# A change to a kernel

A Trainium2 kernel in Tile for eight cores. Each change is traced through the code before it is run; then its result is given, and at the end why.

## The inputs

From the reference program:

~~~python
D_MODEL = 2048
BATCH = 1
SEQ = 512
DEPTH = 1
CHUNK = 64
MIX_WIDTH = D_MODEL
SSM_WIDTH = MIX_WIDTH // 2
POOL_WIDTH = MIX_WIDTH - SSM_WIDTH
SSM_GROUP = 16
SSM_GROUPS = SSM_WIDTH // SSM_GROUP
SSM_STATE = 64
POOL_WINDOWS = (2, 4, 8, 16)
POOL_GROUPS = len(POOL_WINDOWS)
POOL_GROUP = POOL_WIDTH // POOL_GROUPS
D_FF = ((8 * D_MODEL // 3 + 255) // 256) * 256
EPS = 1e-6
DT_MIN = 1e-3
DT_MAX = 1e-1
kernel_name = "hybrid_s5_multiscale_pool_block"
_drawn_inputs = setup_float32
def setup_float32(seed: int = 0) -> dict:
    key = jax.random.key(0)
    ks = jax.random.split(key, 24)
    f32 = jnp.float32
    nrm = lambda k, shape, s: jax.random.normal(k, shape, f32) * s
    gain = lambda k, shape: 1.0 + 0.02 * jax.random.normal(k, shape, f32)
    G, P, H = SSM_GROUPS, SSM_STATE, SSM_GROUP
    lam_im0 = jnp.pi * jnp.arange(P, dtype=f32)
    return {
        "x": jax.random.normal(ks[0], (BATCH, SEQ, D_MODEL), f32),
        "norm_mix": gain(ks[1], (DEPTH, D_MODEL)),
        "w_in": nrm(ks[2], (DEPTH, D_MODEL, MIX_WIDTH), D_MODEL ** -0.5),
        "lambda_re": -0.5 + 0.01 * jax.random.normal(ks[3], (DEPTH, G, P), f32),
        "lambda_im": lam_im0 + 0.01 * jax.random.normal(ks[4], (DEPTH, G, P), f32),
        "log_step": jax.random.uniform(ks[5], (DEPTH, G), f32, math.log(DT_MIN), math.log(DT_MAX)),
        "b_re": nrm(ks[6], (DEPTH, G, P, H), (2.0 * H) ** -0.5),
        "b_im": nrm(ks[7], (DEPTH, G, P, H), (2.0 * H) ** -0.5),
        "c_re": nrm(ks[8], (DEPTH, G, H, P), (2.0 * P) ** -0.5),
        "c_im": nrm(ks[9], (DEPTH, G, H, P), (2.0 * P) ** -0.5),
        "d_skip": nrm(ks[10], (DEPTH, G, H), 1.0),
        "w_glu": nrm(ks[11], (DEPTH, SSM_WIDTH, SSM_WIDTH), SSM_WIDTH ** -0.5),
        "b_glu": nrm(ks[12], (DEPTH, SSM_WIDTH), 0.01),
        "w_pool": nrm(ks[13], (DEPTH, POOL_GROUPS, POOL_GROUP, POOL_GROUP), POOL_GROUP ** -0.5),
        "b_pool": nrm(ks[14], (DEPTH, POOL_GROUPS, POOL_GROUP), 0.01),
        "pool_scale": gain(ks[15], (DEPTH, POOL_WIDTH)),
        "w_out": nrm(ks[16], (DEPTH, MIX_WIDTH, D_MODEL), MIX_WIDTH ** -0.5),
        "norm_ffn": gain(ks[17], (DEPTH, D_MODEL)),
        "w_gate": nrm(ks[18], (DEPTH, D_MODEL, D_FF), D_MODEL ** -0.5),
        "w_up": nrm(ks[19], (DEPTH, D_MODEL, D_FF), D_MODEL ** -0.5),
        "w_down": nrm(ks[20], (DEPTH, D_FF, D_MODEL), D_FF ** -0.5),
        "norm_final": gain(ks[21], (D_MODEL,)),
    }
def setup_float32(seed=0):
    import zlib
    import numpy as np
    out = dict(_drawn_inputs(seed))
    spreads = {}
    factors = {'norm_mix': 4.434,
     'lambda_re': 64.0,
     'lambda_im': 31.0,
     'log_step': 31.904,
     'b_re': 43.608,
     'b_im': 44.04,
     'c_re': 43.84,
     'c_im': 43.552,
     'b_glu': 186.409,
     'b_pool': 8.0,
     'pool_scale': 5.025,
     'norm_ffn': 12.511,
     'norm_final': 21.157}
    for name, (base, spread) in spreads.items():
        noise = np.random.default_rng([zlib.crc32(name.encode()), seed]).standard_normal(out[name].shape)
        drawn = base * np.exp(spread * noise) if base else spread * noise
        out[name] = __import__('jax').numpy.asarray(drawn.astype(out[name].dtype))
    for name, factor in factors.items():
        out[name] = (out[name] * factor).astype(out[name].dtype)
    return out
def setup_inputs():
    return {k: jnp.asarray(v).astype(jnp.bfloat16) for k, v in setup_float32(0).items()}
~~~

## The kernel

This version passes the check below. Parts that the changes do not touch are left out, as marked.

~~~python
from contextlib import ExitStack
import ml_dtypes
import numpy as np
import concourse.bass as bass
from concourse import mybir
F32 = mybir.dt.float32
BF = mybir.dt.bfloat16
ALU = mybir.AluOpType
ACT = mybir.ActivationFunctionType
AX = ("core_a", "core_b", "hbm")
NCH = 64
T = 8
L = 512
D = 2048
DFF = 704
EPS = 1e-6
TWO_PI = 6.283185307179586
C1 = 6.28125
C2 = float(np.float32(0.0019350051879882812))
C3 = TWO_PI - C1 - C2
MAGIC = 12582912.0
def input_shard_spec():
    g = (None, AX)
    return {
        "x": (None, AX, None),
        "w_out": (None, None, AX),
        "w_glu": (None, None, AX),
        "b_glu": g,
        "lambda_re": g + (None,),
        "lambda_im": g + (None,),
        "log_step": g,
        "b_re": g + (None, None),
        "b_im": g + (None, None),
        "c_re": g + (None, None),
        "c_im": g + (None, None),
        "d_skip": g + (None,),
        "norm_ffn": g,
        "w_gate": (None, None, AX),
        "w_up": (None, None, AX),
        "w_down": (None, AX, None),
    }
def _consts():
    p = np.arange(128)
    f = {}
    f["ident"] = np.eye(128)
    f["halves"] = p[:, None] % 64 == p[None, :] % 64
    f["tok"] = p[:, None] % 64 == np.arange(64)[None, :]
    f["mult"] = np.tile(np.concatenate([np.arange(8), 8.0 * np.arange(NCH), np.arange(9)]), (128, 1))
    gp = p // 64
    f["gp"] = np.stack([gp == 0, gp == 1, -1.0 * (gp == 0), -1.0 * (gp == 1)], 1)
    cg = (p // 16) % 2
    f["cg"] = np.stack([cg == 0, cg == 1], 1)
    f["sel"] = p[:, None] % 16 == np.arange(16)[None, :]
    f["zeros"] = np.zeros((128, 32))
    f["bd"] = p[:, None] // 16 == p[None, :] // 16
    f["jsum"] = p[:, None] % 32 == p[None, :] % 32
    off, cols, n = {}, [], 0
    for k, v in f.items():
        off[k] = (n, n + v.shape[1])
        n += v.shape[1]
        cols.append(v.astype(np.float32))
    fc = np.concatenate(cols, 1).astype(ml_dtypes.bfloat16)
    band = np.zeros((8, 128, 176), ml_dtypes.bfloat16)
    for r in range(8):
        w = (2, 4, 8, 16)[r // 2]
        d = np.arange(144)[None, :] - p[:, None]
        full = np.where((d >= 0) & (d < w), 1.0 / w, 0.0) - (d == 0)
        band[r, :, 0:144] = full
        cnt = np.minimum(np.arange(1, 17), w)[None, :]
        first = np.where((d[:, :16] >= 0) & (d[:, :16] < w), 1.0 / cnt, 0.0) - (d[:, :16] == 0)
        hi = first.astype(ml_dtypes.bfloat16)
        band[r, :, 144:160] = hi
        band[r, :, 160:176] = first - hi.astype(np.float64)
    return fc, off, band.reshape(1024, 176)
def kernel(tc, ins, outs):
    nc = tc.nc
    mul, add, sub = ALU.mult, ALU.add, ALU.subtract
    fc_np, off, band_np = _consts()
    fc_d = nc.inline_tensor(fc_np, name="c_bf")
    band_d = nc.inline_tensor(band_np, name="c_band")
    V, G, S, P, TE = nc.vector, nc.gpsimd, nc.sync, nc.scalar, nc.tensor
    pools = {}
    def open_pool(name, kind="sbuf", **kw):
        es = ExitStack()
        p = es.enter_context((tc.sbuf_pool if kind == "sbuf" else tc.psum_pool)(name=name, bufs=1, **kw))
# ... lines 86 to 92 stand in the diff
        pool = "sb" if name in KEEP else "pa" if name in PA else "pb" if name in PB else "pc" if name in PC else "mid" if "ps2" not in pools else "pb"
        return pools[pool].tile(shape, dt, name=name, **kw)
    sb, es_sb = open_pool("sb")
# ... lines 96 to 113 stand in the diff
    P.dma_start(out=nmx[:], in_=ins["norm_mix"][0].rearrange("(k p) -> k p", p=128))
    vec = t("vec", [12, 128], BF)
    ls = t("ls", [4, 2], BF)
# ... lines 117 to 122 stand in the diff
    S.dma_start(out=w_in[:, :, 0, :], in_=wsrc[:, :, bass.ds(pid * 128, 128)])
    S.dma_start(out=fc[:, 320:], in_=fc_d[:, 320:])
    cf = {k: fc[:, a:b] for k, (a, b) in off.items()}
    ident, sel, zeros32 = cf["ident"], cf["sel"], cf["zeros"]
    cn = [t("cnr", [128, 64], BF), t("cni", [128, 64], BF)]
    bn = [t("bnr", [128, 4, 16], BF), t("bni", [128, 4, 16], BF)]
    for i, nm in enumerate(("re", "im")):
        S.dma_start(out=bn[i][:], in_=ins["b_" + nm][0].rearrange("(q g) p h -> (g p) q h", g=2))
    for i, nm in enumerate(("re", "im")):
        S.dma_start(out=cn[i][:], in_=ins["c_" + nm][0].rearrange("g h p -> (g h) p"))
    wv_load = S.dma_start(out=w_in[:, :, 1, :], in_=wsrc[:, :, bass.ds(pid * 128 + 1024, 128)])
    band = t("band", [128, 176], BF)
    S.dma_start(out=band[:], in_=band_d[bass.ds(pid * 128, 128), :])
    vecb = t("vecb", [20, 128], BF)
    S.dma_start(out=vecb[0:8, :], in_=ins["b_pool"][0].rearrange("k (e p) -> (k e) p", p=128))
    S.dma_start(out=vecb[8:16, :], in_=ins["pool_scale"][0].rearrange("(k p) -> k p", p=128))
    S.dma_start(out=vecb[16:18, :], in_=ins["norm_ffn"][0].rearrange("(k p) -> k p", p=128))
    S.dma_start(out=vecb[18:19, :], in_=ins["b_glu"][:, :])
    S.dma_start(out=vecb[19:20, :], in_=ins["d_skip"][0].rearrange("g h -> (g h)").unsqueeze(0))
    wp = t("wp", [128, 8, 256], BF)
    S.dma_start(out=wp[:], in_=ins["w_pool"][0].rearrange("k (e p) d -> p (k e) d", p=128))
    w_out = t("w_out", [128, 16, 256], BF)
    S.dma_start(out=w_out[:, 8:16], in_=ins["w_out"][0, 1024:2048].rearrange("(k p) n -> p k n", p=128))
# ... lines 146 to 153 stand in the diff
        d = S.dma_start(out=out, in_=in_)
# ... lines 155 to 172 stand in the diff
    hT = [[t(f"hT{i}{k}", [128, 8, 256], BF) for k in range(2)] for i in range(2)]
    ho = t("ho", [128, 8, 8, 16], BF)
    st_own, st = t("st_own", [128, 4]), t("st", [128, 8, 4])
    state = {}
    def collective(shared, n):
        es = ExitStack()
        state["cc"] = es.enter_context(tc.collective(replica_groups=[list(range(8))], shared_outs=[x[:] for x in shared], sems=n))
        state["sems"] = list(state["cc"].sems)
        return es
    def send(dst, src, **kw):
        cc, sem = state["cc"], state["sems"].pop(0)
        inc = cc.remote_dma_broadcast_einops(dst, src, remote_sem=sem, **kw)
# ... lines 185 to 195 stand in the diff
    halves = t("halves", [128, 128])
    V.tensor_copy(halves[:], cf["halves"])
    V.scalar_tensor_tensor(junk[:, 512:1024], xo[:, 512:1024], 1.0, xo[:, 512:1024], mul, mul, accum_out=ssx[:, 1:2])
# ... lines 199 to 214 stand in the diff
    G.tensor_tensor(r64[:], ms[:], mhalf[:, 0:1], ALU.pow)
    xraw = t("xraw", [128, 16, 64], BF)
    xg = [t(f"xg{i}", [128, 4, 2, 64]) for i in range(2)]
    gmv = gm[:].rearrange("p (h i k) -> p i k h", h=2, i=2)
    def gained(i):
# ... lines 220 to 323 stand in the diff
        for gp in range(2):
            V.tensor_scalar(c2[:, gp], cn[i][:], gpf[:, 4 + gp:5 + gp], None, mul)
        cps = r([128, 128], BF)
        TE.transpose(cps[:], c2[:].rearrange("p g s -> p (g s)"), ident)
# ... lines 328 to 338 stand in the diff
    G.tensor_copy(rho[:], em[:, :, 8:9].unsqueeze(1).to_broadcast([128, 2, 4, NCH]))
    G.memset(rho[:, :, :, 0:1], 0.0)
    def xk(i, kk, h):
        return xT[i][:].rearrange("p R (k h t) -> p R k h t", k=4, h=2)[:, :, kk, h, :]
    order = [(i, kk, h) for i in range(2) for kk in range(4) for h in range(2)]
    u = t("u", [128, 512], BF)
    pu = h2([128, 512])
    for n, (i, kk, h) in enumerate(order):
        TE.matmul(pu[:], w_in[:, 8 * h + 4 * i + kk, 0, :], xk(i, kk, h), start=(n == 0), stop=(n == 15))
    P.copy(u[:], pu[:])
    WT = t("WT", [128, 2, 8, 128], BF)
    for i in range(2):
        wps = r([128, 8, 128], BF)
        for l in range(8):
            TE.transpose(wps[:, l, :], ZM[i][0][:, l].rearrange("p q g h -> p (q g h)"), ident)
        if i:
            P.copy(WT[:, i], wps[:])
        else:
            V.tensor_copy(WT[:, i], wps[:])
    vbp = r([128, 20], BF)
    TE.transpose(vbp[:], vecb[:], ident[0:20, 0:20])
    vB = t("vB", [128, 20])
    V.tensor_copy(vB[:], vbp[:])
    bpool, pscale, gffn, bglu, dsk = vB[:, 0:8], vB[:, 8:16], vB[:, 16:18], vB[:, 18:19], vB[:, 19:20]
    Kb = t("Kb", [128, 8, 128], BF)
    bdb = cf["bd"].unsqueeze(1).to_broadcast([128, 4, 128])
    for hf in range(2):
        kps = r([128, 4, 128])
        for l in range(4):
            for i in range(2):
                TE.matmul(kps[:, l, :], ZM[i][0][:, 4 * hf + l].rearrange("p q g h -> p (q g h)"), CT[i][:], start=(i == 0), stop=(i == 1))
        if hf == 0:
            k0 = t("k0", [128, 128])
            V.tensor_tensor(k0[:], kps[:, 0, :], cf["bd"], mul)
            V.scalar_tensor_tensor(Kb[:, 0, :], ident, dsk, k0[:], mul, add)
# ... lines 374 to 385 stand in the diff
        for R in range(8):
            TE.matmul(pv[64 * (R % 2):64 * (R % 2) + 64, R // 2, :], xk(i, kk, h)[:, R, :], w_in[:, 8 * h + 4 * i + kk, 1, :], start=(n == 0 and R < 2), stop=(n == 15), tile_position=(0, 64 * (R % 2)), skip_group_check=True)
    v_sb = t("v_sb", [128, 4, 128], BF)
    P.copy(v_sb[:], pv[:])
    cc1.close()
    es_pa.close()
    es_pc = open_pool("pc", reuse_waits="tile")[1]
    pl_own, pl = t("pl_own", [128, 512], BF), t("pl", [128, 8, 512], BF)
    g_own = t("g_own", [128, 512], BF)
    gT = [t(f"gT{i}", [128, 8, 256], BF) for i in range(2)]
    y_own = [t(f"y_own{i}", [128, 256], BF) for i in range(2)]
# ... lines 397 to 403 stand in the diff
    t1, t2 = t("t1", [128, 2, 4, NCH]), t("t2", [128, 2, 4, NCH])
    for i in range(2):
        V.tensor_tensor(t1[:, i], bri[:, i], cosc, mul)
        V.tensor_tensor(t2[:, i], bri[:, i], sinc, mul)
    zin = t("zin", [128, 2, 4, NCH])
    V.tensor_tensor(zin[:, 0], t1[:, 0], t2[:, 1], add)
    V.tensor_tensor(zin[:, 1], t1[:, 1], t2[:, 0], sub)
    z = t("z", [128, 2, 4, NCH])
    V.tensor_tensor_scan(z[:].rearrange("p i q c -> p (i q c)"), rho[:].rearrange("p i q c -> p (i q c)"), zin[:].rearrange("p i q c -> p (i q c)"), 0.0, mul, add)
    t3, t4 = t("t3", [128, 2, 4, NCH]), t("t4", [128, 2, 4, NCH])
    V.tensor_tensor(t3[:], z[:], cb, mul)
    V.tensor_tensor(t4[:], z[:], sbb, mul)
# ... lines 416 to 440 stand in the diff
        for ct in range(2):
            for dt_ in range(2):
                TE.matmul(fp[:, ct], wpT[:, k, dt_, 128 * ct:128 * ct + 128], w_out[:, 8 + 2 * k + dt_, :], start=(dt_ == 0 and ct == 0), stop=(dt_ == 1), skip_group_check=True)
        P.copy(wf[:, 2 * k:2 * k + 2], fp[:])
    bs = t("bs", [128, 8], BF)
    G.tensor_tensor(bs[:], bpool, pscale, mul)
    bp = r([128, 512])
    for kt in range(2):
        for k in range(8):
            TE.matmul(bp[:, kt:kt + 1], w_out[:, 8 + k, 128 * kt:128 * kt + 128], bs[:, k:k + 1], start=(k == 0), stop=(k == 7))
    bpo = t("bpo", [128, 2])
    V.tensor_copy(bpo[:], bp[:, 0:2])
    for tt in range(8):
        for i in range(2):
            for q in range(4):
                TE.matmul(yps[32 * q:32 * q + 32, 1:64, tt], ZM[i][1][:, tt, q].rearrange("p g h -> p (g h)"), Sx[i][:, q, 0:63], start=False, stop=(tt == 7 and i == 1), tile_position=(0, 32 * q), skip_group_check=True)
    yf = yps[:].rearrange("p c s -> p (c s)")
    for hf in range(2):
        P.activation(g_own[:, 256 * hf:256 * hf + 256], yf[:, 256 * hf:256 * hf + 256], ACT.Gelu)
        send(gT[hf][:], g_own[:, 256 * hf:256 * hf + 256], repeat=AGP)
    for hf in range(2):
        pg = r([128, 256])
        for k in range(8):
            TE.matmul(pg[:], w_glu[:, k, :], gT[hf][:, k, :], start=(k == 0), stop=(k == 7))
        sg = t(f"sg{hf}", [128, 256])
        P.activation(sg[:], pg[:], ACT.Sigmoid, bias=bglu)
        V.tensor_tensor(y_own[hf][:], sg[:], g_own[:, 256 * hf:256 * hf + 256], mul)
        send(yT[hf][:], y_own[hf][:], repeat=AGP)
    h32 = [t(f"h32{i}", [128, 2, 256]) for i in range(2)]
    sq = t("sq", [128, 2, 512], BF)
    H = [h2([128, 2, 256], name=f"H{hf}") for hf in range(2)]
    for hf in range(2):
        for kt in range(2):
            for k in range(8):
                TE.matmul(H[hf][:, kt], wf[:, k, 128 * kt:128 * kt + 128], pl[:, k, 256 * hf:256 * hf + 256], start=(k == 0 and kt == 0), stop=False, skip_group_check=True)
    for hf in range(2):
        ts_ = slice(256 * hf, 256 * hf + 256)
        for kt in range(2):
# ... lines 479 to 486 stand in the diff
    stp = r([128, 512])
    for a in range(4):
        for kt in range(2):
            TE.matmul(stp[:, a:a + 1], sq[:, kt, 128 * a:128 * a + 128], ones_bf[:], start=(kt == 0), stop=(kt == 1))
    V.tensor_copy(st_own[:], stp[:, 0:4])
    send(st[:], st_own[:], repeat=AGP)
    cc2.close()
    es_ps.close()
    es_pc.close()
# ... lines 496 to 501 stand in the diff
    wload(wd[0:64, 5], ins["w_down"][0, 640:704])
    part = [t(f"part{a}", [128, D], BF) for a in range(4)]
    recv = [t(f"recv{a}", [128, D], BF) for a in range(4)]
    yo = [t(f"yo{a}", [128, 512], BF) for a in range(4)]
    fin = [t(f"fin{a}", [128, 8, 512], BF) for a in range(4)]
    cc3 = collective([*recv, *fin], 8)
    def f(shape, dt=F32):
        return ps.tile(shape, dt, name="f", tag="f", bufs=6)
    ff = t("ff", [128, 6, 512], BF)
    rff = t("rff", [128, 512])
    def gate_up(hf, js):
        ts_ = slice(256 * hf, 256 * hf + 256)
        tiles = {j: f([128, 2, 256]) for j in js}
        for kt in range(2):
            for R in range(8):
                k = 2 * R + kt
                st_, sp_ = (kt == 0 and R == 0), (kt == 1 and R == 7)
                rhs = hT[hf][kt][:, R, :]
                for j in js:
                    for e, w in ((0, wg), (1, wu)):
                        if j == 5 and e:
                            continue
                        if j < 5:
                            TE.matmul(tiles[j][:, e], w[:, k, 128 * j:128 * j + 128], rhs, start=st_ and e == 0, stop=sp_, skip_group_check=True)
                        else:
                            TE.matmul(tiles[j][:, 0], w5[:, k, :], rhs, start=st_, stop=sp_, skip_group_check=True)
        for j in js:
            n = 128 if j < 5 else 64
            gp_ = tiles[j][0:n, 0]
            up_ = tiles[j][:, 1] if j < 5 else tiles[j][64:128, 0]
            gs = pools["pb"].tile([128, 256], F32, name="gs", bufs=3)
            us = pools["pb"].tile([128, 256], F32, name="us", bufs=3)
            sl = pools["pb"].tile([128, 256], F32, name="sl", bufs=3)
            V.tensor_tensor(gs[0:n], gp_, rff[0:n, ts_], mul)
            P.activation(sl[0:n], gs[0:n], ACT.Silu)
            V.tensor_tensor(us[0:n], up_, rff[128 - n:128, ts_], mul)
            G.tensor_tensor(ff[0:n, j, ts_], sl[0:n], us[0:n], mul)
    sts, rt = t("sts", [128, 4]), t("rt", [128, 4])
    V.tensor_reduce(sts[:], st[:].rearrange("p R a -> p a R"), mybir.AxisListType.X, add)
    V.tensor_scalar(sts[:], sts[:], 1.0 / D, EPS, mul, add)
    G.tensor_tensor(rt[:], sts[:], mhalf[:], ALU.pow)
    drt = t("drt", [128, 4, 128])
    V.tensor_tensor(drt[:], cf["ident"].unsqueeze(1).to_broadcast([128, 4, 128]), rt[:].unsqueeze(2).to_broadcast([128, 4, 128]), mul)
    rps = ps.tile([128, 512], F32, name="m", tag="m", bufs=2)
    TE.matmul(rps[:], ones[:], drt[:].rearrange("p a t -> p (a t)"), start=True, stop=True)
    V.tensor_copy(rff[:], rps[:])
    gate_up(0, (0, 1, 2))
    gate_up(0, (3, 4, 5))
    gate_up(1, (0, 1, 2))
    gate_up(1, (3, 4, 5))
    jsf = t("jsf", [128, 128])
    V.tensor_copy(jsf[:], cf["jsum"])
    yas, sss = {}, {}
    def down(a, j):
        pd = f([128, 512])
        for k in range(6):
            n = 128 if k < 5 else 64
            TE.matmul(pd[:], ff[0:n, k, 128 * a:128 * a + 128], wd[0:n, k, 512 * j:512 * j + 512], start=(k == 0), stop=(k == 5))
        if j % 2:
            P.copy(part[a][:, 512 * j:512 * j + 512], pd[:])
        else:
            V.tensor_copy(part[a][:, 512 * j:512 * j + 512], pd[:])
        if j == 3:
            send(recv[a][:], part[a][:], rearrange="R (S p) f -> S (R p) f")
    def resid(a):
        ya = yas[a] = ps.tile([128, 512], F32, name="m", tag="m", bufs=2)
        for j in range(4):
            TE.matmul(ya[32 * j:32 * j + 32, :], zeros32, ff[:, 0, :], start=True, stop=False, tile_position=(0, 32 * j), skip_group_check=True)
        for e in range(4):
            for j in range(4):
                R, kt = 2 * j + e // 2, e % 2
                TE.matmul(ya[32 * j:32 * j + 16, 128 * e:128 * e + 128], ho[:, R, 4 * kt + a, :], ident, start=False, stop=False, tile_position=(0, 32 * j), skip_group_check=True)
    def reduce(a):
        ya = yas[a]
        for j in range(4):
            TE.matmul(ya[32 * j:32 * j + 16, :], sel, recv[a][:, 512 * j:512 * j + 512], start=False, stop=True, tile_position=(0, 32 * j), skip_group_check=True)
        jk = pools["pb"].tile([128, 512], BF, name="jk", bufs=2)
        ss = sss[a] = t(f"ss{a}", [128, 1])
        P.activation(jk[:], ya[:], ACT.Square, accum_out=ss[:])
    def final(a):
        ya = yas[a]
        sp = f([128, 512])
        TE.matmul(sp[:, 0:1], jsf[:], sss[a][:], start=True, stop=True)
        mf, rf = t(f"mf{a}", [128, 1]), t(f"rf{a}", [128, 1])
        V.tensor_scalar(mf[:], sp[:, 0:1], 1.0 / D, EPS, mul, add)
        G.tensor_tensor(rf[:], mf[:], mhalf[:, 0:1], ALU.pow)
        V.scalar_tensor_tensor(yo[a][:], ya[:], rf[:], gfin[:], mul, mul)
        send(fin[a][:], yo[a][:], repeat=AGP)
        for j in range(4):
            dst = outs[0][0, 128 * a:128 * a + 128, 512 * j:512 * j + 512].rearrange("(R p) n -> p R n", p=16)
            S.dma_start(out=dst, in_=fin[a][32 * j:32 * j + 16, :, :])
# ... lines 593 to 606 left out
    manual.close()
# ... lines 608 to 610 left out
~~~

## The check

Each version is built for the chip and then run in the instruction-level simulator with its race detector on. The run must end, and the outputs must be finite and agree with the reference within bounds. A version can fail by a data race, a semaphore race, a deadlock, NaN or inf, wrong values, a read of memory that it has not written, or a refusal by the build. The simulator fills memory that was never written with NaN and refuses most reads of bytes that still belong to an earlier tile. Tile gives a tile its slot at its first write; tiles of one tag take their slots in the order in which the code first writes them, while other ready work may be reordered; a deadlock over slots is found when the kernel is built.

## Change 1, to the kernel above

~~~diff
--- before.py
+++ after.py
@@ -86,7 +86,7 @@
         pools[name] = p
         return p, es
     KEEP = set("wg wu w5 hT00 hT01 hT10 hT11 ho st_own st ff rff xr gfin fc vA vB ones mhalf ones_bf sts rt drt jsf".split())
-    PA = set("xo xT_own0 xT_own1 xT0 xT1 xg0 xg1 xraw w_in Zr0 Zi0 Zr1 Zi1 junk zm01 zm02 zm03 zm04 zm11 zm12 zm13 zm14 cnr cni bnr bni c20 c21 em chp chr chw smp smr smw vec vecb nmx".split())
+    PA = set("xo xT_own0 xT_own1 xT0 xT1 xg0 xg1 w_in Zr0 Zi0 Zr1 Zi1 junk zm01 zm02 zm03 zm04 zm11 zm12 zm13 zm14 cnr cni bnr bni c20 c21 em chp chr chw smp smr smw vec vecb nmx".split())
     PB = set("wd part0 part1 part2 part3 recv0 recv1 recv2 recv3 yo0 yo1 yo2 yo3 fin0 fin1 fin2 fin3".split())
     PC = set("pl_own pl g_own gT0 gT1 y_own0 y_own1 yT0 yT1 t1 t2 zin z t3 t4 h320 h321 hg0 hg1 hb sq sg0 sg1".split())
     def t(name, shape, dt=F32, **kw):
@@ -96,18 +96,16 @@
     mid, es_mid = open_pool("mid")
     pa, es_pa = open_pool("pa")
     manual = ExitStack()
-    manual.enter_context(tc.manual_schedule(engines={mybir.EngineType.PE, mybir.EngineType.DVE, mybir.EngineType.Activation, mybir.EngineType.Pool}))
+    manual.enter_context(tc.manual_schedule(engines={mybir.EngineType.SP, mybir.EngineType.PE, mybir.EngineType.DVE, mybir.EngineType.Activation, mybir.EngineType.Pool}))
     ones = t("ones", [128, 128])
     V.memset(ones[:], 1.0)
     mhalf = t("mhalf", [128, 4])
     V.memset(mhalf[:], -0.5)
     ones_bf = t("ones_bf", [128, 1], BF)
     V.memset(ones_bf[:], 1.0)
-    warm = t("warm", [128, 1])
-    P.activation(warm[:], ones[:, 0:1], ACT.Exp)
     xo = t("xo", [128, 1024], BF)
-    for h in range(2):
-        S.dma_start(out=xo[64 * h:64 * h + 64, :], in_=ins["x"][0, :, 1024 * h:1024 * h + 1024])
+    for h, q in ((0, S), (1, P)):
+        q.dma_start(out=xo[64 * h:64 * h + 64, :], in_=ins["x"][0, :, 1024 * h:1024 * h + 1024])
     fc = t("fc", [128, fc_np.shape[1]], BF)
     G.dma_start(out=fc[:, 0:320], in_=fc_d[:, 0:320])
     nmx = t("nmx", [16, 128], BF)
@@ -117,6 +115,8 @@
     P.dma_start(out=ls[:], in_=ins["log_step"][0].rearrange("(q g) -> q g", g=2))
     P.dma_start(out=vec[4:8, :], in_=ins["lambda_re"][0].rearrange("(q g) p -> q (g p)", g=2))
     P.dma_start(out=vec[8:12, :], in_=ins["lambda_im"][0].rearrange("(q g) p -> q (g p)", g=2))
+    warm = t("warm", [128, 1])
+    P.activation(warm[:], ones[:, 0:1], ACT.Exp)
     pid = S.partition_id()
     w_in = t("w_in", [128, 16, 2, 128], BF)
     wsrc = ins["w_in"][0].rearrange("(k p) n -> p k n", p=128)
@@ -146,8 +146,8 @@
     w_glu = t("w_glu", [128, 8, 128], BF)
     S.dma_start(out=w_glu[:], in_=ins["w_glu"][0].rearrange("(k p) n -> p k n", p=128))
     S.dma_start(out=w_out[:, 0:8], in_=ins["w_out"][0, 0:1024].rearrange("(k p) n -> p k n", p=128))
-    wg = t("wg", [128, 16, 640], BF)
-    wu = t("wu", [128, 16, 640], BF)
+    wg = t("wg", [128, 16, DFF], BF)
+    wu = t("wu", [128, 16, DFF], BF)
     w5 = t("w5", [128, 16, 128], BF)
     chain = []
     def wload(out, in_):
@@ -155,18 +155,18 @@
         if len(chain) >= 3:
             tc.add_manual_dep(d.ins, chain[-3].ins.name, mybir.DependencyInfo(mybir.DependencyClass.Sync, mybir.DependencyReason.DATA), reason="pace")
         chain.append(d)
+        return d
     def wsub(nm):
         return ins[nm][0].rearrange("(R e p) n -> p R e n", p=128, e=2)
-    for c0, c1 in ((0, 384), (384, 640)):
+    def wload_cols(c0, c1, after=None):
         for e in range(2):
             for R in range(0, 8, 2):
                 for w, nm in ((wg, "w_gate"), (wu, "w_up")):
-                    wload(w[:].rearrange("p (R e) n -> p R e n", e=2)[:, R:R + 2, e, c0:c1], wsub(nm)[:, R:R + 2, e, c0:c1])
-    for e, nm in ((0, "w_gate"), (1, "w_up")):
-        wload(w5[:, :, 64 * e:64 * e + 64], ins[nm][0].rearrange("(k p) n -> p k n", p=128)[:, :, 640:704])
-    gfin = t("gfin", [128, 512], BF)
-    for j in range(4):
-        S.dma_start(out=gfin[32 * j:32 * j + 32, :], in_=ins["norm_final"][512 * j:512 * j + 512].unsqueeze(0).to_broadcast([32, 512]))
+                    d = wload(w[:].rearrange("p (R e) n -> p R e n", e=2)[:, R:R + 2, e, c0:c1], wsub(nm)[:, R:R + 2, e, c0:c1])
+                    if after is not None:
+                        tc.add_manual_dep(d.ins, after.ins.name, mybir.DependencyInfo(mybir.DependencyClass.Sync, mybir.DependencyReason.DATA), reason="pace")
+                        after = None
+    wload_cols(0, 384)
     xT_own = [t(f"xT_own{i}", [128, 512], BF) for i in range(2)]
     xT = [t(f"xT{i}", [128, 8, 512], BF) for i in range(2)]
     xr = t("xr", [128, 8, 2, 64], BF)
@@ -185,11 +185,14 @@
         cc.wait_inc(sem, inc, acquire=[dst])
     AGP = "R p f -> S p R f"
     ps, es_ps = open_pool("ps1", "psum")
-    cc1 = collective([xT[0], xT[1], xr], 3)
+    cc1 = collective([xT[0], xT[1]], 2)
     def r(shape, dt=F32, name="r"):
         return ps.tile(shape, dt, name=name, tag="r", bufs=2)
     def h2(shape, dt=F32, name="h2"):
         return ps.tile(shape, dt, name=name, tag="h2", bufs=2)
+    gpf = t("gpf", [128, 6])
+    V.tensor_copy(gpf[:, 0:4], cf["gp"])
+    V.tensor_copy(gpf[:, 4:6], cf["cg"])
     junk = t("junk", [128, 1024], BF)
     ssx = t("ssx", [128, 2])
     P.activation(junk[:, 0:512], xo[:, 0:512], ACT.Square, accum_out=ssx[:, 0:1])
@@ -199,16 +202,19 @@
     gps = h2([128, 16], BF)
     TE.transpose(gps[:], nmx[:], ident[0:16, 0:16])
     tps = []
-    for i in range(2):
+    def flip(i):
         tp = r([128, 4, 128], BF)
         for kk in range(4):
             TE.transpose(tp[:, kk, :], xo[:, 512 * i + 128 * kk:512 * i + 128 * kk + 128], ident)
         tps.append(tp[:].rearrange("p k (h t) -> p k h t", h=2))
-    gm = t("gm", [128, 16])
-    V.tensor_copy(gm[:], gps[:])
+    flip(0)
     pss = h2([128, 512])
     TE.matmul(pss[:, 0:1], halves[:], ssx[:, 1:2], start=True, stop=False)
     TE.matmul(pss[:, 0:1], halves[:], ssx[:, 0:1], start=False, stop=True)
+    flip(1)
+    gm = t("gm", [128, 16])
+    V.tensor_copy(gm[:], gps[:])
+    V.tensor_copy(vec[0:4, :].rearrange("q (g p) -> q g p", g=2), ls[:].unsqueeze(2).to_broadcast([4, 2, 64]))
     ms = t("ms", [128, 1])
     V.tensor_scalar(ms[:], pss[:, 0:1], 1.0 / D, EPS, mul, add)
     r64 = t("r64", [128, 1])
@@ -220,104 +226,95 @@
         V.tensor_tensor(xg[i][:], tps[i], gmv[:, i].unsqueeze(3).to_broadcast([128, 4, 2, 64]), mul)
         P.copy(xraw[:].rearrange("p (h i k) t -> p i k h t", h=2, i=2)[:, i], tps[i])
     gained(0)
+    vps = r([128, 12], BF)
+    TE.transpose(vps[:], vec[:], ident[0:12, 0:12])
+    vA = t("vA", [128, 12])
+    V.tensor_copy(vA[:], vps[:])
+    lam_r, lam_i = vA[:, 4:8], vA[:, 8:12]
+    step = t("step", [128, 4])
+    P.activation(step[:], vA[:, 0:4], ACT.Exp)
+    lq, l2, inv = t("lq", [128, 4]), t("l2", [128, 4]), t("inv", [128, 4])
+    are, th = t("are", [128, 4]), t("th", [128, 4])
+    a0, _ = off["mult"]
+    em = t("em", [128, 4, 9])
+    n0, fr = t("n0", [128, 4]), t("fr", [128, 4])
+    def chain1():
+        V.tensor_tensor(lq[:], lam_r, lam_r, mul)
+        V.tensor_tensor(l2[:], lam_i, lam_i, mul)
+        V.tensor_tensor(th[:], lam_i, step[:], mul)
+        V.tensor_tensor(are[:], lam_r, step[:], mul)
+        V.tensor_scalar(n0[:], th[:], 1.0 / TWO_PI, MAGIC, mul, add)
+        V.tensor_tensor(em[:], are[:].unsqueeze(2).to_broadcast([128, 4, 9]), fc[:, a0 + 72:a0 + 81].unsqueeze(1).to_broadcast([128, 4, 9]), mul)
+        P.activation(em[:], em[:], ACT.Exp)
+        V.tensor_scalar(n0[:], n0[:], -MAGIC, None, add)
+        V.tensor_tensor(lq[:], lq[:], l2[:], add)
+        V.scalar_tensor_tensor(fr[:], n0[:], -C1, th[:], mul, add)
+        V.reciprocal(inv[:], lq[:])
+        V.scalar_tensor_tensor(fr[:], n0[:], -C2, fr[:], mul, add)
+    def trig(E_, nm, n, mcol, mid=None):
+        fl, rn, w = (t(nm + x, [128, 2, 4, n]) for x in "prw")
+        E_.scalar_tensor_tensor(fl[:, 0], fr[:].unsqueeze(2).to_broadcast([128, 4, n]), 1.0 / TWO_PI, fc[:, mcol:mcol + n].unsqueeze(1).to_broadcast([128, 4, n]), mul, mul)
+        E_.tensor_scalar(fl[:, 1], fl[:, 0], 0.25, None, add)
+        E_.tensor_scalar(rn[:], fl[:], MAGIC, -MAGIC, add, add)
+        E_.tensor_tensor(w[:], fl[:], rn[:], sub)
+        o = t(nm + "o", [128, 2, 4, n])
+        P.activation(o[:], w[:], ACT.Sin, scale=6.283185)
+        return o
     dr = t("dr", [128, 64])
     V.tensor_scalar(dr[:], cf["tok"], r64[:], 0.5, mul, mul)
+    chain1()
     prx = h2([128, 512])
     TE.matmul(prx[:, 0:64], ones[:], dr[:], start=True, stop=True)
     rbc = prx[:, 0:64].unsqueeze(1).to_broadcast([128, 8, 64])
-    V.tensor_copy(vec[0:4, :].rearrange("q (g p) -> q g p", g=2), ls[:].unsqueeze(2).to_broadcast([4, 2, 64]))
     for i in range(2):
         if i:
             gained(1)
         xs = V.tensor_tensor(xT_own[i][:].rearrange("p (k t) -> p k t", t=64), xg[i][:].rearrange("p k h t -> p (k h) t"), rbc, mul)
         send(xT[i][:], xT_own[i][:], repeat=AGP)
-    send(xr[:], xraw[:].rearrange("d (S m) t -> d S m t", m=2), rearrange="R d S m t -> S d R m t")
     tc.add_manual_dep(wv_load.ins, xs.ins.name, mybir.DependencyInfo(mybir.DependencyClass.Sync, mybir.DependencyReason.DATA), reason="pace")
-    vps = r([128, 12], BF)
-    TE.transpose(vps[:], vec[:], ident[0:12, 0:12])
-    vA = t("vA", [128, 12])
-    V.tensor_copy(vA[:], vps[:])
-    lam_r, lam_i = vA[:, 4:8], vA[:, 8:12]
     wsc = h2([128, 512])
     for _ in range(8):
         TE.matmul(wsc[:], ident, xo[:, 0:512], start=True, stop=True)
-    step = t("step", [128, 4])
-    P.activation(step[:], vA[:, 0:4], ACT.Exp)
-    are, th = t("are", [128, 4]), t("th", [128, 4])
-    V.tensor_tensor(are[:], lam_r, step[:], mul)
-    V.tensor_tensor(th[:], lam_i, step[:], mul)
-    a0, _ = off["mult"]
-    em = t("em", [128, 4, 9])
-    V.tensor_tensor(em[:], are[:].unsqueeze(2).to_broadcast([128, 4, 9]), fc[:, a0 + 72:a0 + 81].unsqueeze(1).to_broadcast([128, 4, 9]), mul)
-    P.activation(em[:], em[:], ACT.Exp)
-    n0 = t("n0", [128, 4])
-    V.tensor_scalar(n0[:], th[:], 1.0 / TWO_PI, None, mul)
-    V.tensor_scalar(n0[:], n0[:], MAGIC, None, add)
-    V.tensor_scalar(n0[:], n0[:], -MAGIC, None, add)
-    fr = t("fr", [128, 4])
-    V.scalar_tensor_tensor(fr[:], n0[:], -C1, th[:], mul, add)
-    V.scalar_tensor_tensor(fr[:], n0[:], -C2, fr[:], mul, add)
-    V.scalar_tensor_tensor(fr[:], n0[:], -C3, fr[:], mul, add)
-    V.tensor_scalar(fr[:], fr[:], 1.0 / TWO_PI, None, mul)
-    def trig(E_, nm, n, mcol):
-        fl, rn, w = (t(nm + x, [128, 2, 4, n]) for x in "prw")
-        E_.tensor_tensor(fl[:, 0], fr[:].unsqueeze(2).to_broadcast([128, 4, n]), fc[:, mcol:mcol + n].unsqueeze(1).to_broadcast([128, 4, n]), mul)
-        E_.tensor_scalar(fl[:, 1], fl[:, 0], 0.25, None, add)
-        E_.tensor_scalar(rn[:], fl[:], MAGIC, None, add)
-        E_.tensor_scalar(rn[:], rn[:], -MAGIC, None, add)
-        E_.tensor_tensor(w[:], fl[:], rn[:], sub)
-        E_.tensor_scalar(w[:], w[:], 0.5, -0.5, ALU.min, ALU.max)
-        o = t(nm + "o", [128, 2, 4, n])
-        P.activation(o[:], w[:], ACT.Sin, scale=6.283185)
-        return o
     scs = trig(V, "sm", 8, a0)
     pr, pi = t("pr", [128, 4, 8]), t("pi", [128, 4, 8])
     V.tensor_tensor(pr[:], em[:, :, 0:8], scs[:, 1], mul)
     V.tensor_tensor(pi[:], em[:, :, 0:8], scs[:, 0], mul)
     M = [t("Mr", [128, 4, 2]), t("Mi", [128, 4, 2])]
-    q1, q2, inv = t("q1", [128, 4]), t("q2", [128, 4]), t("inv", [128, 4])
     nr = t("nr", [128, 4])
+    qa = [t(f"qa{i}", [128, 4]) for i in range(4)]
     V.tensor_scalar(nr[:], pr[:, :, 1], -1.0, None, add)
-    V.tensor_tensor(q1[:], lam_r, lam_r, mul)
-    V.tensor_tensor(q2[:], lam_i, lam_i, mul)
-    V.tensor_tensor(q1[:], q1[:], q2[:], add)
-    V.reciprocal(inv[:], q1[:])
-    q3, q4 = t("q3", [128, 4]), t("q4", [128, 4])
-    V.tensor_tensor(q3[:], nr[:], lam_r, mul)
-    V.tensor_tensor(q4[:], pi[:, :, 1], lam_i, mul)
-    V.tensor_tensor(q3[:], q3[:], q4[:], add)
-    V.tensor_tensor(M[0][:, :, 0], q3[:], inv[:], mul)
-    V.tensor_tensor(q3[:], pi[:, :, 1], lam_r, mul)
-    V.tensor_tensor(q4[:], nr[:], lam_i, mul)
-    V.tensor_tensor(q3[:], q3[:], q4[:], sub)
-    V.tensor_tensor(M[1][:, :, 0], q3[:], inv[:], mul)
-    V.tensor_copy(M[0][:, :, 1], pr[:, :, 1])
-    V.tensor_copy(M[1][:, :, 1], pi[:, :, 1])
-    gpf = t("gpf", [128, 6])
-    V.tensor_copy(gpf[:, 0:4], cf["gp"])
-    V.tensor_copy(gpf[:, 4:6], cf["cg"])
+    V.tensor_tensor(qa[1][:], pi[:, :, 1], lam_i, mul)
+    V.tensor_tensor(qa[2][:], pi[:, :, 1], lam_r, mul)
+    V.tensor_tensor(qa[0][:], nr[:], lam_r, mul)
+    V.tensor_tensor(qa[3][:], nr[:], lam_i, mul)
+    V.tensor_tensor(qa[0][:], qa[0][:], qa[1][:], add)
+    V.tensor_tensor(qa[2][:], qa[2][:], qa[3][:], sub)
+    V.tensor_tensor(M[0][:, :, 0], qa[0][:], inv[:], mul)
+    V.tensor_tensor(M[1][:, :, 0], qa[2][:], inv[:], mul)
+    G.tensor_copy(M[0][:, :, 1], pr[:, :, 1])
+    G.tensor_copy(M[1][:, :, 1], pi[:, :, 1])
     ZM = [[t(f"ZM{i}{k}", [128, 8, 4, 2, 16], BF) for k in range(2)] for i in range(2)]
-    def cmul(E_, out_r, out_i, ar, ai, br, bi, shape, nm):
-        p1, p2 = t(nm + "1", shape), t(nm + "2", shape)
-        E_.tensor_tensor(p1[:], ar, br, mul)
-        E_.tensor_tensor(p2[:], ai, bi, mul)
-        E_.tensor_tensor(out_r, p1[:], p2[:], sub)
-        p3, p4 = t(nm + "3", shape), t(nm + "4", shape)
-        E_.tensor_tensor(p3[:], ar, bi, mul)
-        E_.tensor_tensor(p4[:], ai, br, mul)
-        E_.tensor_tensor(out_i, p3[:], p4[:], add)
+    def cmul(E1, E2, out_r, out_i, ar, ai, br, bi, shape, nm):
+        p1, p2, p3, p4 = (t(nm + x, shape) for x in "1234")
+        E2.tensor_tensor(p3[:], ar, bi, mul)
+        E1.tensor_tensor(p1[:], ar, br, mul)
+        E1.tensor_tensor(p2[:], ai, bi, mul)
+        E2.tensor_tensor(p4[:], ai, br, mul)
+        E1.tensor_tensor(out_r, p1[:], p2[:], sub)
+        E2.tensor_tensor(out_i, p3[:], p4[:], add)
     def zpart(E_, k, yv, masked):
         X = [t(f"Xr{k}", [128, 4, 16]), t(f"Xi{k}", [128, 4, 16])]
         Z = [t(f"Zr{k}", [128, 8, 4, 16], BF), t(f"Zi{k}", [128, 8, 4, 16], BF)]
         mb = [m[:, :, k].unsqueeze(2).to_broadcast([128, 4, 16]) for m in M]
-        cmul(E_, X[0][:], X[1][:], mb[0], mb[1], yv[0], yv[1], [128, 4, 16], f"xm{k}")
+        cmul(E_, E_, X[0][:], X[1][:], mb[0], mb[1], yv[0], yv[1], [128, 4, 16], f"xm{k}")
         pb = [p_[:].rearrange("p q l -> p l q").unsqueeze(3).to_broadcast([128, 8, 4, 16]) for p_ in (pr, pi)]
         xq = [x[:].unsqueeze(1).to_broadcast([128, 8, 4, 16]) for x in X]
-        cmul(E_, Z[0][:], Z[1][:], pb[0], pb[1], xq[0], xq[1], [128, 8, 4, 16], f"zm{k}")
+        cmul(E_, G, Z[0][:], Z[1][:], pb[0], pb[1], xq[0], xq[1], [128, 8, 4, 16], f"zm{k}")
         for i in range(2):
             for gp in range(2):
                 m = gpf[:, gp + (2 if (i and k) else 0):][:, 0:1]
                 masked(ZM[i][k][:, :, :, gp, :].rearrange("p l q h -> p (l q) h"), Z[i][:].rearrange("p l q c -> p (l q) c"), m)
+    zpart(V, 0, [bn[0][:], bn[1][:]], lambda o, x, m: V.tensor_scalar(o, x, m, None, mul))
     Yc, CT = [t("Yr", [128, 4, 16]), t("Yi", [128, 4, 16])], []
     for i in range(2):
         c2 = t(f"c2{i}", [128, 2, 64], BF)
@@ -328,11 +325,6 @@
         ct = t(f"CT{i}", [128, 128], BF)
         P.activation(ct[:], cps[:], ACT.Copy, scale=1.0 if i == 0 else -1.0)
         CT.append(ct)
-        cv = ct[:].rearrange("p (q g h) -> p q g h", q=4, g=2)
-        G.tensor_tensor(Yc[i][:], cv[:, :, 0], cv[:, :, 1], add)
-        if i:
-            G.tensor_scalar(Yc[i][:], Yc[i][:], -1.0, None, mul)
-    zpart(V, 0, [bn[0][:], bn[1][:]], lambda o, x, m: V.tensor_scalar(o, x, m, None, mul))
     cho = trig(V, "ch", NCH, a0 + 8)
     sinc, cosc = cho[:, 0], cho[:, 1]
     rho = t("rho", [128, 2, 4, NCH])
@@ -374,12 +366,23 @@
             V.tensor_tensor(Kb[:, 1:4], kps[:, 1:4], bdb[:, 0:3], mul)
         else:
             V.tensor_tensor(Kb[:, 4:8], kps[:], bdb, mul)
+    wpT = t("wpT", [128, 4, 2, 256], BF)
+    for k in range(4):
+        for dt_ in range(2):
+            tp = r([128, 256], BF)
+            for ct in range(2):
+                TE.transpose(tp[:, 128 * ct:128 * ct + 128], wp[:, 2 * k + ct, 128 * dt_:128 * dt_ + 128], ident)
+            P.activation(wpT[:, k, dt_], tp[:], ACT.Copy, scale=pscale[:, 2 * k + dt_:2 * k + dt_ + 1])
     psB = ps.tile([128, 4, 512], F32, name="psB")
     u8 = u[:].rearrange("p (c s) -> p c s", s=T)
     for s_ in range(8):
         for i in range(2):
             for q in range(4):
                 TE.matmul(psB[:, q, 64 * i:64 * i + 64], WT[32 * q:32 * q + 32, i, 7 - s_, :], u8[32 * q:32 * q + 32, :, s_], start=(s_ == 0 and i == 0), stop=(s_ == 7 and i == 1), tile_position=(32 * q, 0), skip_group_check=True)
+    for i in range(2):
+        cv = CT[i][:].rearrange("p (q g h) -> p q g h", q=4, g=2)
+        G.tensor_tensor(Yc[i][:], cv[:, :, 0], cv[:, :, 1], add)
+    G.tensor_scalar(Yc[1][:], Yc[1][:], -1.0, None, mul)
     zpart(G, 1, [Yc[0][:], Yc[1][:]], lambda o, x, m: P.activation(o, x, ACT.Copy, scale=m))
     pv = h2([128, 4, 128])
     for n, (i, kk, h) in enumerate(order):
@@ -397,7 +400,17 @@
     yT = [t(f"yT{i}", [128, 8, 256], BF) for i in range(2)]
     hg = [t(f"hg{i}", [128, 2, 256], BF) for i in range(2)]
     hb = t("hb", [128, 2, 512], BF)
-    cc2 = collective([pl, *gT, *yT, *hT[0], *hT[1], ho, st], 11)
+    cc2 = collective([pl, xr, *gT, *yT, *hT[0], *hT[1], ho, st], 12)
+    pp = r([128, 512])
+    TE.matmul(pp[:, 0:16], v_sb[:, 0, :], band[:, 144:160], start=True, stop=False, skip_group_check=True)
+    TE.matmul(pp[:, 0:16], v_sb[:, 0, :], band[:, 160:176], start=False, stop=False, skip_group_check=True)
+    TE.matmul(pp[:, 16:144], v_sb[:, 0, :], band[:, 16:144], start=False, stop=False, skip_group_check=True)
+    for a in range(1, 4):
+        n = min(144, 512 - 128 * a)
+        TE.matmul(pp[:, 128 * a:128 * a + n], v_sb[:, a, :], band[:, 0:n], start=False, stop=(a == 3), skip_group_check=True)
+    P.copy(pl_own[:], pp[:])
+    send(pl[:], pl_own[:], repeat=AGP)
+    send(xr[:], xraw[:].rearrange("d (S m) t -> d S m t", m=2), rearrange="R d S m t -> S d R m t")
     bri = psB[:, :, 0:128].rearrange("p q (i c) -> p i q c", i=2)
     cb = cosc.unsqueeze(1).to_broadcast([128, 2, 4, NCH])
     sbb = sinc.unsqueeze(1).to_broadcast([128, 2, 4, NCH])
@@ -416,25 +429,9 @@
     Sx = [t("Sr", [128, 4, NCH], BF), t("Si", [128, 4, NCH], BF)]
     V.tensor_tensor(Sx[0][:], t3[:, 0], t4[:, 1], sub)
     V.tensor_tensor(Sx[1][:], t3[:, 1], t4[:, 0], add)
-    pp = r([128, 512])
-    TE.matmul(pp[:, 0:16], v_sb[:, 0, :], band[:, 144:160], start=True, stop=False, skip_group_check=True)
-    TE.matmul(pp[:, 0:16], v_sb[:, 0, :], band[:, 160:176], start=False, stop=False, skip_group_check=True)
-    TE.matmul(pp[:, 16:144], v_sb[:, 0, :], band[:, 16:144], start=False, stop=False, skip_group_check=True)
-    for a in range(1, 4):
-        n = min(144, 512 - 128 * a)
-        TE.matmul(pp[:, 128 * a:128 * a + n], v_sb[:, a, :], band[:, 0:n], start=False, stop=(a == 3), skip_group_check=True)
-    P.copy(pl_own[:], pp[:])
-    send(pl[:], pl_own[:], repeat=AGP)
     yps = h2([128, 64, 8])
     for l in range(8):
         TE.matmul(yps[:, :, l:8], Kb[:, l, :], u8[:, :, 0:8 - l], start=(l == 0), stop=False, skip_group_check=True)
-    wpT = t("wpT", [128, 4, 2, 256], BF)
-    for k in range(4):
-        for dt_ in range(2):
-            tp = r([128, 256], BF)
-            for ct in range(2):
-                TE.transpose(tp[:, 128 * ct:128 * ct + 128], wp[:, 2 * k + ct, 128 * dt_:128 * dt_ + 128], ident)
-            P.activation(wpT[:, k, dt_], tp[:], ACT.Copy, scale=pscale[:, 2 * k + dt_:2 * k + dt_ + 1])
     wf = t("wf", [128, 8, 256], BF)
     for k in range(4):
         fp = r([128, 2, 256])
@@ -479,8 +476,9 @@
             for k in range(8):
                 TE.matmul(H[hf][:, kt], w_out[:, k, 128 * kt:128 * kt + 128], yT[hf][:, k, :], start=False, stop=(k == 7), skip_group_check=True)
             V.scalar_tensor_tensor(h32[hf][:, kt].rearrange("p (R t) -> p R t", t=64), H[hf][:, kt].rearrange("p (R t) -> p R t", t=64), bpo[:, kt:kt + 1], xr[:].rearrange("p R k t -> p k R t")[:, kt, 4 * hf:4 * hf + 4], add, add)
-            V.tensor_scalar(hg[hf][:, kt], h32[hf][:, kt], gffn[:, kt:kt + 1], None, mul)
+            hgi = V.tensor_scalar(hg[hf][:, kt], h32[hf][:, kt], gffn[:, kt:kt + 1], None, mul)
             send(hT[hf][kt][:], hg[hf][:, kt], repeat=AGP)
+            hlast = hgi
             G.tensor_copy(hb[:, kt, ts_], h32[hf][:, kt])
             P.activation(sq[:, kt, ts_], h32[hf][:, kt], ACT.Square)
     send(ho[:], hb[:].rearrange("d k (a S p) -> d (k a) S p", a=4, S=8), rearrange="R d m S p -> S d R m p")
@@ -496,6 +494,12 @@
     es_mid.close()
     ps, es_ps = open_pool("ps2", "psum", reuse_waits="tile")
     es_pb = open_pool("pb", reuse_waits="tile")[1]
+    wload_cols(384, DFF, after=hlast)
+    for e, w in ((0, wg), (1, wu)):
+        G.tensor_copy(w5[:, :, 64 * e:64 * e + 64], w[:, :, 640:704])
+    gfin = t("gfin", [128, 512], BF)
+    for j in range(4):
+        S.dma_start(out=gfin[32 * j:32 * j + 32, :], in_=ins["norm_final"][512 * j:512 * j + 512].unsqueeze(0).to_broadcast([32, 512]))
     wd = t("wd", [128, 6, D], BF)
     for k in range(5):
         wload(wd[:, k], ins["w_down"][0, 128 * k:128 * k + 128])
~~~

### Trace

1. The diff, in order.
- `PA` loses `xraw`, so it goes to pool "mid".
- `manual_schedule` gains SP, and `warm` moves later. The second `xo` half loads on the Activation queue.
- `wg`/`wu` widen from 640 to 704 columns. `wload_cols(0, 384)` stays early; the rest moves after `es_mid.close()`, behind `hlast`. `w5` is then copied by Pool, and `gfin` moves late.
- `cc1` has 2 semaphores and `cc2` has 12; `xr` moves to `cc2`.
- `gpf` moves early. `flip(i)` splits the transposes (tag r) around `pss` (tag h2). The `vec`, `vps`, `vA` and `step` work moves earlier.
- `chain1` and `trig` fuse operations and drop C3 and the clamp.
- `cmul` takes two engines, and `Yc` moves after the `psB` matmuls.
- `wpT` and `pp` move earlier.

2. SP in program order. `wv_load` has a Sync edge on `xs`, which is written much later in the code. Does `xs` need anything that SP issues after `wv_load`? Going back from `xs`: `xg` needs `tps` (from `xo`, first on SP and on Activation) and `gm` (from `nmx`, Activation queue). `rbc` needs `dr`, which needs `tok` at fc columns 256–319 (Pool DMA) and `r64`. VectorE also runs `gpf` (fc columns 401–406) and `chain1` (mult, columns 320–400) first. Those columns come from `fc[:, 320:]`, which SP issues before `wv_load`. `vec` and `ls` are on the Activation queue. Nothing `xs` needs lies behind `wv_load`, so that edge closes no cycle.

3. Later SP order. The 16 early wloads wait on `chain[-3]`, always an earlier DMA. The first late load waits on `hlast`, the VectorE `hg` write for hf=1, kt=1, which is earlier in the code. `after = None` then leaves the other 15 to the pacing and the SP order. The `wd` loads follow, waiting on slots whose readers are earlier in the code. The engine that issues a remote send is not shown; even on SP, each send precedes the reads and stores that need it.

4. Tag r, 2 slots. flip(0) takes slot 0 and flip(1) slot 1. `vps` needs slot 0 again; `gained(0)`, both the `xg` multiply and the `xraw` copy, precedes it in code. The first `cps` needs one free slot; the `vA` copy, which reads `vps`, and `gained(1)`, which reads the other tile, both also precede it. In the middle, the 8 `wpT` transposes follow `kps`, each drained by its own `P.activation`. `pp` comes next, and `P.copy(pl_own[:], pp[:])` precedes the `fp` tiles. First writes and drains stay in a feasible order.

5. Tag h2: gps 0, pss 1, prx 0, wsc 1, then pu, pv, yps, H0 and H1. `prx` needs `gm` to have read `gps`, and that copy is above it. `wsc` needs `ms` to have read `pss`. `pu` needs one free slot: `wsc` has no reader, and both `xs` reads of `prx` stand above `pu`. With 2 r banks, 2 h2 banks and 4 for `psB`, PSUM holds exactly 8 banks.

6. Cross-engine circle at the head? PE: gps, flip(0), pss, flip(1), vps, prx. VectorE: gm, the vec copy, ms, xg[0], vA, dr, chain1, xs. Activation: xraw part 0, step, em exp, xraw part 1. `vps` needs the vec copy; `vA` needs `vps`; `step` needs `vA`; `th` needs `step`; `prx` needs `dr`, ahead of `chain1`. Every edge points backward in code.

7. Semaphores. `cc1` sends xT[0] and xT[1]: 2. `cc2` sends pl, xr, gT×2, yT×2, hT×4, ho and st: 1+1+2+2+4+1+1 = 12, equal to the count passed; the shared list has the same 12 tiles. Each send pops its own semaphore and waits with `acquire=[dst]`.

8. `xraw` lifetime. The send now stands after `es_pa.close()`. With `xraw` in "mid", closed only after `cc2.close()`, its bytes are not handed to "pc". Left in "pa", it would have been read after that pool's close; the PA edit avoids that. `xr` is in KEEP, and its first read, `h32`, comes after the send.

9. Space. sb is about 84 KB with 45056 bytes of wg and wu, mid about 53 KB, pa about 63 KB. The sum of about 200 KB stands under about 208 KiB by more than 5 KiB. The later phase, sb plus about 106 KB of pb, is smaller.

10. `w5`. Who writes columns 640:704? `wload_cols(384, DFF)` covers 384 to 703 for all R pairs and both e. Pool copies the gate to 0:64 and up to 64:128, the old layout, SBUF to SBUF, legal for GpSimd. Its next compute work, `rt`, only starts later. `gate_up` with j<5 stops at column 640.

11. Numerics. `n0` does `th/2π` then `+MAGIC` in one instruction, and `rn` does `+MAGIC, -MAGIC` in one. Does the intermediate round to fp32? The Trainium skill says VectorE computes in FP32 internally, each slice a full fp32 ALU, so the rounding survives; `fl` of 0.25 gives rn 0 and w 0.25. `log_step` scaled by 31.904 lies near −220 to −73, so `step` is at most about 1e-32, `th` is tiny, and C3 contributes nothing. `|w|` stays within 0.5 after rounding, and the scale 6.283185 keeps the Sin argument below π without the clamp. Moving the 1/2π factor into `trig` preserves `fl`. `mult` up to 504 is exact in bf16. `inv` divides by at least about 32², so no infinity.

12. `cmul` split. For `zm0` VectorE writes Z[0] and Pool Z[1], each from its own temporaries: p1 and p2 on E1, p3 and p4 on E2. The masked VectorE reads of Z[1] wait on Pool through Tile's dependency. `zpart` 0 reads only `M[..., 0]`, written by VectorE; column 1, written by Pool, is read by `zpart` 1. `inv` comes from `chain1`. The VectorE operands here all start at partition 0, so the quadrant hazard does not arise.

13. Moved readers. `wpT` uses `pscale` from `vB`, copied above; `wp` comes from SP. `Yc` reads `CT`, and `zpart(G, 1)` follows it while "pa" is still open, so `Zr1` and the `zm1` tiles are valid. `pp` waits on `v_sb`, whose Activation copy follows the ZM masks that Pool feeds; Pool's work there needs CT, pr, pi and M only, all earlier. `bri` now follows `pp` but reads other banks.

14. Weighing. No certain fault was found. The riskiest new thing is SP in program order holding `wv_load` on a later VectorE instruction; it is closed because `S.dma_start(out=fc[:, 320:]...)` precedes `wv_load` and the remaining inputs of `xs` use other queues or earlier SP loads. The riskiest moved access, `xraw` after "pa" closes, is closed by its removal from `PA`. Residual risk lies in where the unseen library issues sends. The forecast is that the version passes.

Verdict before the run: it passes the check (chance of passing: 80 in 100).

### Result

The version passed the check.

## Why change 1 passed

A near version deadlocked:

~~~text
concourse.bass_interp.DeadlockException: Deadlock detected!
Tile r_216 (needed by I-217, InstMatmult from kernel.py::215) is waiting for a slot of tag 'r' (without tag= or offset=, a tile's tag is its name) of pool 'ps1' (bufs=2); all of that tag's slots are held by r_205, r_210.
If the tiles on a line above must be live at the same time, raise bufs= for their tag or give some of them another tag.
Core 0, ins I-138, InstDMACopy from kernel.py::133 deadlocked waiting for instruction I-262, InstTensorTensor from kernel.py::270 to complete in instruction I-138
[cut]
~~~

From that version to this one:

~~~diff
--- before.py
+++ after.py
@@ -202,14 +202,29 @@
     gps = h2([128, 16], BF)
     TE.transpose(gps[:], nmx[:], ident[0:16, 0:16])
-    pss = h2([128, 512])
-    TE.matmul(pss[:, 0:1], halves[:], ssx[:, 1:2], start=True, stop=False)
-    TE.matmul(pss[:, 0:1], halves[:], ssx[:, 0:1], start=False, stop=True)
     tps = []
-    for i in range(2):
+    def flip(i):
         tp = r([128, 4, 128], BF)
         for kk in range(4):
             TE.transpose(tp[:, kk, :], xo[:, 512 * i + 128 * kk:512 * i + 128 * kk + 128], ident)
         tps.append(tp[:].rearrange("p k (h t) -> p k h t", h=2))
+    flip(0)
+    pss = h2([128, 512])
+    TE.matmul(pss[:, 0:1], halves[:], ssx[:, 1:2], start=True, stop=False)
+    TE.matmul(pss[:, 0:1], halves[:], ssx[:, 0:1], start=False, stop=True)
+    flip(1)
+    gm = t("gm", [128, 16])
+    V.tensor_copy(gm[:], gps[:])
     V.tensor_copy(vec[0:4, :].rearrange("q (g p) -> q g p", g=2), ls[:].unsqueeze(2).to_broadcast([4, 2, 64]))
+    ms = t("ms", [128, 1])
+    V.tensor_scalar(ms[:], pss[:, 0:1], 1.0 / D, EPS, mul, add)
+    r64 = t("r64", [128, 1])
+    G.tensor_tensor(r64[:], ms[:], mhalf[:, 0:1], ALU.pow)
+    xraw = t("xraw", [128, 16, 64], BF)
+    xg = [t(f"xg{i}", [128, 4, 2, 64]) for i in range(2)]
+    gmv = gm[:].rearrange("p (h i k) -> p i k h", h=2, i=2)
+    def gained(i):
+        V.tensor_tensor(xg[i][:], tps[i], gmv[:, i].unsqueeze(3).to_broadcast([128, 4, 2, 64]), mul)
+        P.copy(xraw[:].rearrange("p (h i k) t -> p i k h t", h=2, i=2)[:, i], tps[i])
+    gained(0)
     vps = r([128, 12], BF)
     TE.transpose(vps[:], vec[:], ident[0:12, 0:12])
@@ -246,17 +261,4 @@
         P.activation(o[:], w[:], ACT.Sin, scale=6.283185)
         return o
-    gm = t("gm", [128, 16])
-    V.tensor_copy(gm[:], gps[:])
-    ms = t("ms", [128, 1])
-    V.tensor_scalar(ms[:], pss[:, 0:1], 1.0 / D, EPS, mul, add)
-    r64 = t("r64", [128, 1])
-    G.tensor_tensor(r64[:], ms[:], mhalf[:, 0:1], ALU.pow)
-    xraw = t("xraw", [128, 16, 64], BF)
-    xg = [t(f"xg{i}", [128, 4, 2, 64]) for i in range(2)]
-    gmv = gm[:].rearrange("p (h i k) -> p i k h", h=2, i=2)
-    def gained(i):
-        V.tensor_tensor(xg[i][:], tps[i], gmv[:, i].unsqueeze(3).to_broadcast([128, 4, 2, 64]), mul)
-        P.copy(xraw[:].rearrange("p (h i k) t -> p i k h t", h=2, i=2)[:, i], tps[i])
-    gained(0)
     dr = t("dr", [128, 64])
     V.tensor_scalar(dr[:], cf["tok"], r64[:], 0.5, mul, mul)
~~~

The order most easily broken was that of tag `r`, with `bufs=2`. `flip(0)` and `flip(1)` hold both slots, and `vps = r([128, 12], BF)` is the third tile. Its transpose can start only when both readers of the first tile, the `xg` multiply on VectorE and the `xraw` copy on ScalarE, are done. Those are `gained(0)`, which stands directly above `vps`, with `gm` and `vec` copied before it.

The near version had `gained(0)` far below, after `vA` and `step`. Under `manual_schedule` VectorE keeps program order, so the multiply stood behind the `vA` copy, which needs `vps`, and `vps` needs the multiply. ScalarE has the same circle: the `xraw` copy stood behind `step`.

The message fits. `r_216`, needed by I-217, waits while `r_205` and `r_210` hold all slots. Counted from the hunk headers, line 215 of the near version is the transpose into `vps`, so `r_216` is `vps`, and the only tiles of tag `r` before it are the two flipped ones. Line 133 is `wv_load` and line 270 is `xs`. I-138 waiting for I-262 is thus that manual edge, and it is a victim: the edge also stands in the passing version, where `gained(0)` lets `xs` run.

That a tile waits for a free slot of its tag is what the message reports. That an engine under `manual_schedule` keeps code order is inferred: had VectorE and ScalarE been free to run `gained(0)` first, the slot would have come free. The near version gave no program.

On a chip. No chip run of this version is shown, and a pass in the simulator leaves that open.

The trace in hindsight. Step 4 decided it: "`gained(0)`, both the `xg` multiply and the `xraw` copy, precedes it in code". Step 6 closes the rest of the circle through `vA` and `step`. Step 14 nevertheless ranks the `wv_load` edge as riskiest; the near version's deadlock shows that edge only as a victim.

Two counts are false. Step 3, "The 16 early wloads wait on `chain[-3]`": the test `len(chain) >= 3` leaves the first three free, so 13 wait. Step 4, "the 8 `wpT` transposes": there are 8 tiles and 16 transposes, two per tile. Neither changes the outcome.

Step 3's doubt about the engine that issues sends rested on the unseen library; this pass settles that it builds and runs. The totals in step 9 are estimates; the build settles that they fit.

To carry over. When a tile of a shared tag is first written earlier in a manually scheduled kernel, check that every reader of the tile whose slot it takes stands before, on its own engine, anything that needs the new tile.
